# Last head pair of the forgetting attention: projection by sequence half, and half-granular readiness that lets its scores and weighting start early

A Trainium2 kernel in Tile, reviewed for correctness before it was run.

## The reference

~~~python
import jax, jax.numpy as jnp
from jax import lax
import numpy as np
D_MODEL = 1024
BATCH = 1
SEQ = 1024
DEPTH = 2
A_HEADS = 4
A_KEY_DIM = 128
A_VAL_DIM = 128
A_KEY_WIDTH = A_HEADS * A_KEY_DIM
A_WIDTH = A_HEADS * A_VAL_DIM
HGRN_CHUNK = 64
B_WIDTH = D_MODEL - A_WIDTH
B_BLOCKS = 8
B_BLOCK_DIM = B_WIDTH // B_BLOCKS
B_CONV = 4
RG_C = 8.0
C_HEADS = 16
C_HEAD_DIM = D_MODEL // C_HEADS
Q_BLOCK = 128
D_FF = 2816
FFN_CONV = 3
EPS = 1e-6
N_EVEN = (DEPTH + 1) // 2
N_ODD = DEPTH // 2
EVEN_SIZES = (A_KEY_WIDTH, A_KEY_WIDTH, A_WIDTH, A_WIDTH, B_WIDTH, B_WIDTH)
EVEN_IN = sum(EVEN_SIZES)
ODD_SIZES = (D_MODEL, D_MODEL, D_MODEL, C_HEADS)
ODD_IN = sum(ODD_SIZES)
kernel_name = 'hybrid_hgrn2_rglru_fox_convffn'
def rms_norm(x, gain):
    xf = x.astype(jnp.float32)
    y = xf * lax.rsqrt(jnp.mean(xf * xf, axis=-1, keepdims=True) + EPS)
    return (y * gain.astype(jnp.float32)).astype(x.dtype)
def split_cols(t, sizes):
    return jnp.split(t, list(np.cumsum(sizes)[:-1]), axis=-1)
def causal_dwconv(x, w, b):
    K, C = w.shape
    y = lax.conv_general_dilated(x, w[:, None, :].astype(x.dtype), window_strides=(1,),
                                 padding=[(K - 1, 0)], dimension_numbers=('NWC', 'WIO', 'NWC'),
                                 feature_group_count=C)
    return y + b.astype(x.dtype)
def hgrn2_mix(q, f_logit, v, g, lb, norm_gain):
    Bsz, T, _ = q.shape
    N = T // HGRN_CHUNK
    def heads(t, d):
        return t.reshape(Bsz, N, HGRN_CHUNK, A_HEADS, d).transpose(0, 3, 1, 2, 4)
    forget = lb + (1.0 - lb) * jax.nn.sigmoid(f_logit.astype(jnp.float32))
    qh = heads(jax.nn.silu(q.astype(jnp.float32)), A_KEY_DIM)
    kh = heads(1.0 - forget, A_KEY_DIM)
    bcum = jnp.cumsum(heads(jnp.log(forget), A_KEY_DIM), axis=3)
    vh = heads(v.astype(jnp.float32), A_VAL_DIM)
    b_last = bcum[:, :, :, -1:]
    q_dec = qh * jnp.exp(bcum)
    scores = jnp.einsum('bhnck,bhnsk->bhncs', q_dec, kh * jnp.exp(-bcum))
    causal = jnp.tril(jnp.ones((HGRN_CHUNK, HGRN_CHUNK), dtype=bool))
    scores = jnp.where(causal, scores, 0.0)
    o_intra = jnp.einsum('bhncs,bhnsv->bhncv', scores, vh)
    chunk_upd = jnp.einsum('bhnck,bhncv->bhnkv', kh * jnp.exp(b_last - bcum), vh)
    chunk_dec = jnp.exp(b_last[:, :, :, 0])
    def step(S, inp):
        dec, upd = inp
        return dec[..., None] * S + upd, S
    S0 = jnp.zeros((Bsz, A_HEADS, A_KEY_DIM, A_VAL_DIM), jnp.float32)
    _, S_prev = lax.scan(step, S0, (jnp.moveaxis(chunk_dec, 2, 0), jnp.moveaxis(chunk_upd, 2, 0)))
    S_prev = jnp.moveaxis(S_prev, 0, 2)
    o = o_intra + jnp.einsum('bhnck,bhnkv->bhncv', q_dec, S_prev)
    o = o.transpose(0, 2, 3, 1, 4).reshape(Bsz, T, A_HEADS, A_VAL_DIM)
    o = o * lax.rsqrt(jnp.mean(o * o, axis=-1, keepdims=True) + EPS)
    o = o * norm_gain.astype(jnp.float32).reshape(A_HEADS, A_VAL_DIM)
    return o.reshape(Bsz, T, A_WIDTH) * jax.nn.sigmoid(g.astype(jnp.float32))
def block_diag(x, w, b):
    xb = x.reshape(x.shape[0], x.shape[1], B_BLOCKS, B_BLOCK_DIM)
    return jnp.einsum('btni,nij->btnj', xb, w.astype(jnp.float32)).reshape(x.shape) + b.astype(jnp.float32)
def rglru_mix(x_br, y_br, conv_w, conv_b, wa, ba, wx, bx, lam):
    xf = causal_dwconv(x_br, conv_w, conv_b).astype(jnp.float32)
    r = jax.nn.sigmoid(block_diag(xf, wa, ba))
    i = jax.nn.sigmoid(block_diag(xf, wx, bx))
    log_a = -RG_C * r * jax.nn.softplus(-lam.astype(jnp.float32))
    a = jnp.exp(log_a)
    u = jnp.sqrt(-jnp.expm1(2.0 * log_a)) * (i * xf)
    def combine(left, right):
        a1, b1 = left
        a2, b2 = right
        return a1 * a2, a2 * b1 + b2
    _, h = lax.associative_scan(combine, (a, u), axis=1)
    return h * jax.nn.gelu(y_br.astype(jnp.float32))
def fox_attention(q, k, v, f_logit):
    Bsz, T, _ = q.shape
    def heads(t):
        return t.astype(jnp.float32).reshape(Bsz, T, C_HEADS, C_HEAD_DIM).transpose(0, 2, 1, 3)
    qh = heads(q) * (C_HEAD_DIM ** -0.5)
    kh, vh = heads(k), heads(v)
    c = jnp.cumsum(jax.nn.log_sigmoid(f_logit.astype(jnp.float32)), axis=1).transpose(0, 2, 1)
    outs = []
    for blk in range(T // Q_BLOCK):
        s0 = blk * Q_BLOCK
        end = s0 + Q_BLOCK
        logits = jnp.einsum('bhqd,bhkd->bhqk', qh[:, :, s0:end], kh[:, :, :end])
        logits = logits + c[:, :, s0:end, None] - c[:, :, None, :end]
        mask = (s0 + jnp.arange(Q_BLOCK))[:, None] >= jnp.arange(end)[None, :]
        p = jax.nn.softmax(jnp.where(mask, logits, -jnp.inf), axis=-1)
        outs.append(jnp.einsum('bhqk,bhkd->bhqd', p, vh[:, :, :end]))
    o = jnp.concatenate(outs, axis=2)
    return o.transpose(0, 2, 1, 3).reshape(Bsz, T, D_MODEL)
def conv_ffn(x, w_up, conv_w, conv_b, w_down):
    hid = causal_dwconv(x @ w_up, conv_w, conv_b)
    gate, val = jnp.split(hid, 2, axis=-1)
    return (jax.nn.gelu(gate) * val) @ w_down
def setup_inputs(seed: int = 0) -> dict:
    key = jax.random.key(seed)
    ks = jax.random.split(key, 20)
    f32 = jnp.float32
    nrm = jax.random.normal
    a0 = jax.random.uniform(ks[11], (N_EVEN, B_WIDTH), f32, 0.9 ** (1.0 / RG_C), 0.999 ** (1.0 / RG_C))
    return {
        'x': nrm(ks[0], (BATCH, SEQ, D_MODEL), f32),
        'norm_gains': 1.0 + 0.1 * nrm(ks[1], (DEPTH, 4, D_MODEL), f32),
        'even_w_in': nrm(ks[2], (N_EVEN, D_MODEL, EVEN_IN), f32) * D_MODEL ** -0.5,
        'hgrn_lb_logits': 0.1 * nrm(ks[3], (DEPTH + 1, A_KEY_WIDTH), f32),
        'hgrn_norm': 1.0 + 0.1 * nrm(ks[4], (N_EVEN, A_WIDTH), f32),
        'rg_conv_w': nrm(ks[5], (N_EVEN, B_CONV, B_WIDTH), f32) * B_CONV ** -0.5,
        'rg_conv_b': 0.01 * nrm(ks[6], (N_EVEN, B_WIDTH), f32),
        'rg_wa': nrm(ks[7], (N_EVEN, B_BLOCKS, B_BLOCK_DIM, B_BLOCK_DIM), f32) * B_BLOCK_DIM ** -0.5,
        'rg_ba': 0.01 * nrm(ks[8], (N_EVEN, B_WIDTH), f32),
        'rg_wx': nrm(ks[9], (N_EVEN, B_BLOCKS, B_BLOCK_DIM, B_BLOCK_DIM), f32) * B_BLOCK_DIM ** -0.5,
        'rg_bx': 0.01 * nrm(ks[10], (N_EVEN, B_WIDTH), f32),
        'rg_lambda': jnp.log(a0) - jnp.log1p(-a0),
        'even_w_out': nrm(ks[12], (N_EVEN, A_WIDTH + B_WIDTH, D_MODEL), f32) * (A_WIDTH + B_WIDTH) ** -0.5,
        'odd_w_in': nrm(ks[13], (N_ODD, D_MODEL, ODD_IN), f32) * D_MODEL ** -0.5,
        'fox_f_bias': jax.random.uniform(ks[14], (N_ODD, C_HEADS), f32, 1.0, 5.0),
        'odd_w_out': nrm(ks[15], (N_ODD, D_MODEL, D_MODEL), f32) * D_MODEL ** -0.5,
        'ffn_w_up': nrm(ks[16], (DEPTH, D_MODEL, 2 * D_FF), f32) * D_MODEL ** -0.5,
        'ffn_conv_w': nrm(ks[17], (DEPTH, FFN_CONV, 2 * D_FF), f32) * FFN_CONV ** -0.5,
        'ffn_conv_b': 0.01 * nrm(ks[18], (DEPTH, 2 * D_FF), f32),
        'ffn_w_down': nrm(ks[19], (DEPTH, D_FF, D_MODEL), f32) * D_FF ** -0.5,
    }
def reference(x, norm_gains, even_w_in, hgrn_lb_logits, hgrn_norm, rg_conv_w, rg_conv_b, rg_wa, rg_ba,
              rg_wx, rg_bx, rg_lambda, even_w_out, odd_w_in, fox_f_bias, odd_w_out,
              ffn_w_up, ffn_conv_w, ffn_conv_b, ffn_w_down):
    lb_all = jnp.cumsum(jax.nn.softmax(hgrn_lb_logits.astype(jnp.float32), axis=0), axis=0)
    for l in range(DEPTH):
        g = norm_gains[l]
        h = rms_norm(x, g[0])
        if l % 2 == 0:
            e = l // 2
            qa, fa, ia, ga, xb, yb = split_cols(h @ even_w_in[e], EVEN_SIZES)
            oa = hgrn2_mix(qa, fa, ia, ga, lb_all[l], hgrn_norm[e])
            ob = rglru_mix(xb, yb, rg_conv_w[e], rg_conv_b[e], rg_wa[e], rg_ba[e], rg_wx[e], rg_bx[e], rg_lambda[e])
            mix = jnp.concatenate([oa, ob], axis=-1).astype(h.dtype) @ even_w_out[e]
        else:
            o = l // 2
            qc, kc, vc, fc = split_cols(h @ odd_w_in[o], ODD_SIZES)
            mix = fox_attention(qc, kc, vc, fc + fox_f_bias[o]).astype(h.dtype) @ odd_w_out[o]
        x = x + rms_norm(mix, g[1])
        h = rms_norm(x, g[2])
        x = x + rms_norm(conv_ffn(h, ffn_w_up[l], ffn_conv_w[l], ffn_conv_b[l], ffn_w_down[l]), g[3])
    return x
_drawn_inputs = setup_inputs
def setup_inputs(seed=0):
    import zlib
    import numpy as np
    out = dict(_drawn_inputs(seed))
    spreads = {}
    factors = {'hgrn_lb_logits': 8.0, 'rg_ba': 34.946, 'rg_bx': 25.755, 'ffn_conv_b': 4.76}
    for name, (base, spread) in spreads.items():
        noise = np.random.default_rng([zlib.crc32(name.encode()), seed]).standard_normal(out[name].shape)
        drawn = base * np.exp(spread * noise) if base else spread * noise
        out[name] = __import__('jax').numpy.asarray(drawn.astype(out[name].dtype))
    for name, factor in factors.items():
        out[name] = (out[name] * factor).astype(out[name].dtype)
    return out
~~~

## The kernel before

This version passed the check below.

Parts that the change does not touch are left out, as marked.

~~~python
from contextlib import ExitStack
import concourse.bass as bass
import concourse.tile as tile
from concourse import mybir
from concourse.masks import make_identity
from concourse._compat import with_exitstack
F32 = mybir.dt.float32
F32R = mybir.dt.float32r
I32 = mybir.dt.int32
BF16 = mybir.dt.bfloat16
U8 = mybir.dt.uint8
AF = mybir.ActivationFunctionType
ALU = mybir.AluOpType
AX = mybir.AxisListType
PSUM = bass.MemoryType.PSUM
DRAM = bass.MemoryType.DRAM
P = 128
D = 1024
T = 1024
KT = D // P
HT = 512
NH = T // HT
DFF = 2816
FT = DFF // P
EPS = 1e-6
NEG = -3.0e38
NSLOT = 23
NHALF = 11
KEY_STEPS, SCORE_STEPS, GATE_STEPS, MIX_STEPS, OUT_STEPS = 26, 8, 14, 20, 20
NORM_STEPS, DOWN_NORM_STEPS, TURN_STEPS = ((36, 46), (36, 30)), (36, 56), 2
AHEAD = 6
HF = FT // 2
PASSES = ((0, 1), (2, 3)), ((0, 1), (2,), (3,))
# ... lines 34 to 54 left out
):
    nc = tc.nc
    act, dve, pe, pool = nc.scalar, nc.vector, nc.tensor, nc.gpsimd
    const = ctx.enter_context(tc.tile_pool(name="const", bufs=1))
    dram = ctx.enter_context(tc.tile_pool(name="dram", bufs=1, space=DRAM))
    small = ctx.enter_context(tc.tile_pool(name="small", bufs=3))
    psp = ctx.enter_context(tc.tile_pool(name="psp", bufs=2, space=PSUM))
    rawp = ctx.enter_context(tc.tile_pool(name="rawp", bufs=3))
    wp = ctx.enter_context(tc.tile_pool(name="wp", bufs=4))
    hpool = ctx.enter_context(tc.tile_pool(name="hpool", bufs=4))
# ... lines 65 to 67 left out
    def open_stage(**bufs):
# ... lines 69 to 72 left out
        for name, n in bufs.items():
            pools[name] = stage[0].enter_context(tc.tile_pool(name=name, bufs=n, reuse_waits="tile"))
# ... lines 75 to 78 left out
    def slot(name, shape=(P, D), dt=F32):
        return pools["s4"].tile(list(shape), dt, tag="s4", name=name)
    def half_slot(name, shape=(P, HT), dt=F32):
        return pools["s2"].tile(list(shape), dt, tag="s2", name=name)
    def pair_slot(name, dt=F32):
        if "pt" not in pools:
            return half_slot(name, dt=dt)
        if pair[0] is not pools["pt"] or pair[1] == 2:
            pair[:] = pools["pt"], 0, pools["pt"].tile([P, 2, HT], dt, tag="pt", name=name)
        pair[1] += 1
        return pair[2][:, pair[1] - 1]
    def bank(name):
        return psp.tile([P, HT], F32, tag="b4", name=name, bufs=4)
    def pj():
        return psp.tile([P, HT], F32, tag="pj", name="pj")
    def tr():
        return psp.tile([P, 4, P], F32, tag="tr", name="tr")
    x_rows = [x[0, t * P : (t + 1) * P, :] for t in range(8)]
    out_rows = [out[0, t * P : (t + 1) * P, :] for t in range(8)]
    mids = [
        [dram.tile([P, D], F32, tag=f"mid{i}_{t}", name=f"mid{i}_{t}") for t in range(8)]
        for i in range(3)
    ]
    hidden = [
        {
            nm: [dram.tile([P, n, HT] if n > 1 else [P, HT], F32, tag=f"{nm}_{l}_{f}", name=f"{nm}_{l}_{f}") for f in range(HF)]
# ... lines 105 to 108 left out
    started = [dram.tile([P, 2, HT], F32, tag=f"started{f}", name=f"started{f}") for f in range(AHEAD)]
    ident = const.tile([P, P], F32, name="ident")
# ... lines 111 to 124 left out
    def rsqrt(v, n, tagp):
        y = small.tile([P, n], F32, tag=f"ry{n}", name=f"ry_{tagp}")
        c = small.tile([P, n], F32, tag=f"rc{n}", name=f"rc_{tagp}")
# ... lines 128 to 145 left out
    def load_split(src, a, alloc=None):
        b = HT // a
        raw = rawp.tile([P, a, b], F32, tag="raw", name="raw")
        nc.sync.dma_start(out=raw, in_=src)
        if alloc is None:
            hl = wp.tile([P, 2, a, b], F32R, tag="hl", name="hl")
# ... lines 152 to 174 left out
    def new_half(i):
        return tuple(hpool.tile([P, KT, HT], F32R, tag="hT", name=f"h{s}{i}") for s in "hl")
    def new_h():
        return [new_half(i) for i in range(NH)]
    def rows_cols():
        return [hpool.tile([P, KT, HT], F32, tag="hT", name=f"hb{i}") for i in range(NH)]
# ... lines 181 to 187 left out
    def root(a, b):
        nv, y, c = (small.tile([P, 1], F32, tag=f"r{t}", name=f"r{t}") for t in "vyc")
# ... lines 190 to 199 left out
    def moments(n, parts):
        if n == 1:
            return root(*parts)
        ss = small.tile([P, n], F32, tag=f"m{n}", name="ss")
# ... lines 204 to 210 left out
    def norm_rows(xts, g, spare=None):
        n = len(xts)
        ss = small.tile([P, n], F32, tag=f"ss{n}", name="ss")
# ... lines 214 to 246 left out
    def tok_proj(half, tiles, wsrc, xsrc, gpost, dst, tail, early, passes=((0, 1, 2, 3),), beside=None, part=None, recent=None):
        nk = len(tiles)
        ss0 = small.tile([P, 4], F32, tag="ss0", name="ss0")
        ss1 = small.tile([P, 4], F32, tag="ss1", name="ss1")
# ... lines 251 to 334 left out
    def combined(raws, begun, busy=pool):
        a11, a12, a21, a22 = raws
        def split_of(src, eng):
            w = wp.tile([P, 2, 4, P], F32R, tag="hl", name="hl")
# ... lines 339 to 341 left out
        def mixed(eng, a, b, op):
            t = pools["ws"].tile([P, 4, P], F32, tag="ws", name="ws")
# ... lines 344 to 346 left out
        if begun:
# ... lines 348 to 350 left out
            yield split_of(mixed(busy, a11, a21, ALU.subtract), dve)
            yield split_of(mixed(dve, a12, s2, ALU.subtract), dve)
            yield split_of(a22, dve)
            return
        yield split_of(a11, pool)
        yield split_of(s1, dve)
        s2 = mixed(dve, s1, a11, ALU.subtract)
        yield split_of(s2, dve)
        yield split_of(mixed(dve, a12, s2, ALU.subtract), dve)
        yield split_of(mixed(pool, a11, a21, ALU.subtract), dve)
        yield split_of(a12, pool)
        yield split_of(a22, dve)
    def up(l, hb, load_first, begin_down):
        cw = cws[l]
        def operand(own):
            shape = [P, 2, 4, HT]
            if own:
                return pools["ops"].tile(shape, F32R, tag="ops", name="op")
            return hpool.tile(shape, F32R, tag="hT", name="op")
# ... lines 370 to 372 left out
        def raw(f, s, i, own=None):
            own = "uraw" in pools and (s == 0 or own)
            name = "uraw" if own else "raw"
            t = (pools["uraw"] if own else rawp).tile([P, 4, P], F32, tag=name, name=name)
            nc.sync.dma_start(out=t, in_=w_up[l, s * FT + f, i].rearrange("p (k c) -> p k c", k=4))
            return t
        def tap(name="tap"):
            return pools["tap"].tile([P, HT], F32, tag="tap", name=name)
        def room(name):
            tag = "cc" if name == "c" else "cy"
            return pools[tag].tile([P, T], F32, tag=tag, name=name)
        def product(o, a, b, start):
            for k in range(4):
                mm3(o, a[:, 0, k], a[:, 1, k], b[:, 0, k], b[:, 1, k], start and k == 0, k == 3, True)
                run_later()
        def conv(s, f, c):
# ... lines 389 to 401 left out
        first = [slice(0, HT), slice(HT, T)]
        order = [f + i * HF for f in range(HF) for i in range(2)]
        for n in range(0, AHEAD, 2):
            ws = [[], []]
            for i in range(2):
                for e, f in enumerate(order[n : n + 2]):
                    a = raw(f, 0, i)
                    w = wp.tile([P, 2, 4, P], F32R, tag="hl", name="hl")
# ... lines 410 to 427 left out
        def factors(n):
            f = order[n]
            raws = [raw(f, s, i, n == s == i == 1) for s in range(2) for i in range(2)]
            return combined(raws, n < AHEAD, dve if n < 2 else pool)
# ... lines 432 to 434 left out
        room2 = pools["ops"].tile([P, 2, 4, HT], F32, tag="ops", name="m")
# ... lines 436 to 443 left out
        def rest():
            for b, src in ((t1, h11), (t3, h12), (b22, h22), (t4, h21)):
                for n in range(2):
                    if b is t3:
                        dve.tensor_tensor(out=h12[n], in0=h22[n], in1=h12[n], op=ALU.subtract)
                    split_k(b, 2 * n, src[n])
                yield
        others = rest()
        def sums(n, g0, gt, c):
            f, d, s = order[n], hidden[l], c[:, first[0]]
            if f < HF:
                nc.sync.dma_start(out=d["a11"][f], in_=gt[:, first[0]])
# ... lines 456 to 486 left out
        g0 = None
        for n, f in enumerate(order):
            if n == FT - 4:
                load_first()
# ... lines 491 to 559 left out
            act.copy(c2[:, first[0]], y)
            if n == 0 or n + 1 >= AHEAD:
                ahead()
            vl = conv(1, f, c2)
# ... lines 564 to 567 left out
    def down(l, xsrc, dst, tail, primed):
# ... lines 569 to 574 left out
        def hold(b):
            held[b] = [hpool.tile([P, 8, HT], F32, tag="hT", name="wd"), None]
        def rest_of(b):
            held[b][1] = slot("we", (P, 2, HT))
            if b // 2 not in tens:
                tens[b // 2] = slot("wf", (P, 2, HT))
        def block(b, k):
# ... lines 582 to 584 left out
        def load_row(b, k):
            r0 = (b % 2 * HF + k) * P
            nc.sync.dma_start(out=block(b, k), in_=w_down[l, r0 : r0 + P, b // 2 * HT : (b // 2 + 1) * HT])
        b11, b21, b12, b22 = (lambda k, b=b: block(b, k) for b in range(4))
        rows = [(0, k) for k in (8, 9, 10)] + [(1, k) for k in (8, 9, 10)] + [(b, k) for b in (2, 3) for k in range(HF)]
        def less(out, a, b):
# ... lines 591 to 596 left out
        products = [
            (lambda k: d["a11"][k], b11, None),
            (lambda k: d["a2"][k][:, 0], b21, lambda k: less(b11(k), b12(k), b11(k))),
            (lambda k: d["s21"][k][:, 0], lambda k: t2[k], make_t2),
            (lambda k: d["s21"][k][:, 1], b11, lambda k: less(b21(k), b21(k), b22(k))),
            (lambda k: d["s4"][k], b22, lambda k: less(b12(k), b22(k), b12(k))),
            (lambda k: d["s3"][k], b12, make_t4),
        ]
        steps = [(n, k, range(4)) for n in range(6) for k in range(HF)]
        steps += [(6 + p, k, tts) for p, tts in enumerate(passes) for k in range(HF)]
        raws = {}
        def fetch(i):
# ... lines 609 to 611 left out
            if i < 4:
                r = pools["uraw"].tile([P, 4, P], F32, tag="uraw", name="ar").rearrange("p a b -> p (a b)")
            elif i % 2 or i < 8:
                r = rawp.tile([P, HT], F32, tag="raw", name="ar")
# ... lines 616 to 620 left out
        def keep(k):
            if k < 4 or last:
                if k % 4 == 0:
                    st["keep"] = hpool.tile([P, 4, 2, HT], F32R, tag="hT", name="kept")
                return st["keep"][:, k % 4]
            return slot("kept", (P, 2, HT), F32R) if k < 8 else None
        def make():
# ... lines 628 to 631 left out
            if i >= 4:
                for _ in range(2):
                    if rows:
                        b, kk = rows.pop(0)
                        if held[b] is None:
                            hold(b)
                        if kk >= 8 and held[b][1] is None:
                            rest_of(b)
                        load_row(b, kk)
                while st["fetched"] < min(i + 6, len(steps)):
                    fetch(st["fetched"])
                    st["fetched"] += 1
            if n < 6 and products[n][2]:
                products[n][2](k)
            r = raws.pop(i)
            a = st["ring"][:, i % 4] if i < 8 else st["al"][i % 4]
            w_ = r.shape[-1]
            split(a[:, 0, :w_], a[:, 1, :w_], r)
            if n > 6 and k in kept:
                w = kept[k]
            else:
                w = keep(k) if n == 6 else None
                if w is not None:
                    kept[k] = w
                else:
                    w = wp.tile([P, 2, HT], F32R, tag="hl", name="hl")
# ... lines 658 to 660 left out
        def early():
            st["ring"] = hpool.tile([P, 4, 2, HT], F32R, tag="hT", name="ring")
# ... lines 663 to 668 left out
            for _ in range(4):
                make()
                yield
        def load_first():
            hold(0)
            for k in range(8):
                load_row(0, k)
        def run():
# ... lines 677 to 679 left out
            sums = [[small.tile([P, 4], F32, tag=f"sq{h}{n}", name=f"sq{h}{n}", bufs=1) for n in range(2)] for h in range(2)]
            done = [0]
            def product(accs, start):
                n, _, tts = steps[done[0]]
                for k in range(HF):
                    a, w = made[done[0]]
                    done[0] += 1
                    while len(made) < min(done[0] + 3, len(steps)):
                        make()
                    for j, i in enumerate(tts):
                        cs = slice(j * P, (j + 1) * P)
                        mm3(accs[i], a[:, 0, cs], a[:, 1, cs], w[:, 0], w[:, 1], start and k == 0, k == HF - 1, True)
                        run_later()
            def square(h, n, i, src):
# ... lines 694 to 718 left out
            def finish(h, tts):
                cols = slice(tts[0], tts[-1] + 1)
                rs = moments(len(tts), [sums[h][n][:, cols] for n in ((1, 0) if h and last else (0, 1))])
                xts, spare = [], []
                for i, tt in enumerate(tts):
                    xt = slot("xt")
                    nc.sync.dma_start(out=xt, in_=xsrc[4 * h + tt])
                    y, r = ys[4 * h + tt], rs[:, i : i + 1]
                    if h and last:
                        for cs in (lo, hi):
                            dve.scalar_tensor_tensor(
# ... lines 730 to 757 left out
            for ps in passes:
                product(ya, False)
                for i in ps:
# ... lines 761 to 763 left out
                    else:
                        act.copy(ys[4 + i][:, lo], ya[i])
                        square(1, 0, i, ya[i])
                if primed and ps == passes[-1]:
                    primed()
                rest.append(finish(1, ps))
# ... lines 770 to 777 left out
    fgc = const.tile([P, 3, 4], F32, name="fgc")
    hvec = const.tile([P, 16], F32, name="hvec")
    vec = const.tile([P, 48], F32, name="vec")
    gcol = const.tile([P, KT], F32, name="gcol")
    sph = const.tile([P, 4], F32, name="sph")
    spn = const.tile([P, 4], F32, name="spn")
    cws = [const.tile([P, 4, 2 * FT], F32, name=f"cw{l}") for l in range(2)]
    ones = const.tile([P, P], F32, name="ones")
    fb = const.tile([16, 1], F32, name="fb")
    rh = const.tile([P, 4, 3], F32, name="rh")
    mask = const.tile([P, 4, P], U8, name="mask")
    causal = const.tile([P, HT], BF16, name="causal")
# ... lines 790 to 792 left out
    def mixer_vectors():
        lbv = vec[:, 0:12].rearrange("p (r h) -> p r h", r=3)
        mx = small.tile([P, 4], F32, tag="mx", name="mx", bufs=1)
        dve.tensor_tensor(out=mx, in0=lbv[:, 0], in1=lbv[:, 1], op=ALU.max)
        dve.tensor_tensor(out=mx, in0=mx, in1=lbv[:, 2], op=ALU.max)
        ex = small.tile([P, 3, 4], F32, tag="ex", name="ex", bufs=1)
        for i in range(3):
# ... lines 800 to 809 left out
    def decay_vectors():
        lam = vec[:, 44:48]
        e = small.tile([P, 4], F32, tag="se", name="se", bufs=1)
        a1 = small.tile([P, 4], F32, tag="sa", name="sa", bufs=1)
        a2 = small.tile([P, 4], F32, tag="sb", name="sb", bufs=1)
        dve.scalar_tensor_tensor(out=e, in0=lam, scalar=-1.0, in1=lam, op0=ALU.mult, op1=ALU.min)
        act.activation(out=e, in_=e, func=AF.Exp)
        log1p_into(sph, e, a1, a2)
        dve.tensor_scalar(out=a1, in0=lam, scalar1=-1.0, scalar2=0.0, op0=ALU.mult, op1=ALU.max)
        dve.scalar_tensor_tensor(out=sph, in0=sph, scalar=2.0, in1=a1, op0=ALU.mult, op1=ALU.add)
        dve.tensor_scalar(out=sph, in0=sph, scalar1=4.0, scalar2=None, op0=ALU.mult)
        dve.tensor_scalar(out=spn, in0=sph, scalar1=-1.0, scalar2=None, op0=ALU.mult)
    mix = [[None] * NH for _ in range(8)]
    h = new_h()
    scz = [half_slot("scz", (P, 4, P)) for _ in range(NH)]
    def masks():
        mtmp = half_slot("mtmp", (P, 2, 64))
# ... lines 827 to 837 left out
        for z in scz:
            pool.memset(z, 0.0)
    vals = [[slot("v", (P, 2, HT)) for _ in range(2)] for _ in range(NH)]
    def value(hd, half, i):
        return vals[half][i // 2][:, i % 2, hd * P : (hd + 1) * P]
    def hgrn_blocks(hd):
# ... lines 844 to 846 left out
        def both(nm):
            if nm not in tiles:
                tiles[nm] = slot(nm, (P, NH, HT))
            return tiles[nm]
        def forget(half, o):
# ... lines 852 to 856 left out
        def decays():
# ... lines 858 to 860 left out
            act.activation(out=fg, in_=fg, func=AF.Ln)
            for i in range(NH):
                cs = slice(i * HT, (i + 1) * HT)
                dve.tensor_tensor_scan(b[:, cs], rst, fg[:, cs], 0.0, ALU.mult, ALU.add)
# ... lines 865 to 871 left out
            def turn(half):
# ... lines 873 to 875 left out
                act.copy(both("kt")[:, half], kT.rearrange("p a b -> p (a b)"))
            for half in range(NH):
                after(KEY_STEPS + 2 * half, lambda half=half: turn(half))
        def query(half, o):
            q, y = both("q")[:, half], half_slot("s")
# ... lines 881 to 884 left out
        def gate(half, o):
            sg = both("sg")[:, half]
            scaled(sg, o, half)
            act.activation(out=sg, in_=sg, func=AF.Tanh, scale=0.5)
            after(SCORE_STEPS, lambda: scores(half))
        def scores(half):
            fg, k1, q, kt = (both(nm)[:, half] for nm in ("fg", "k1", "q", "kt"))
            kt = kt.rearrange("p (a b) -> p a b", b=P)
# ... lines 893 to 906 left out
            for n in range(8):
# ... lines 908 to 919 left out
                prev[0] = s
            after(8, lambda: combine(half, states))
        def combine(half, states):
            q, sg, sc = both("q")[:, half], both("sg")[:, half], scz[half]
# ... lines 924 to 937 left out
            ss = small.tile([P, 4], F32, tag="ss4", name="ss4")
# ... lines 939 to 958 left out
    def rg_x(c):
        cc = slice(c, c + 1)
        bdw = const.tile([P, 2, P], F32, tag="bdw", name="bdw")
        nc.gpsimd.dma_start(out=bdw, in_=w_gates[c].rearrange("p (a b) -> p a b", a=2))
        xfs, gas, gxs, ws = (slot(n, (P, NH, HT)) for n in ("xf", "ga", "gx", "w"))
        def conv(half, o):
            xf, y = xfs[:, half], half_slot("s")
# ... lines 966 to 968 left out
            for d in (1, 2, 3):
# ... lines 970 to 973 left out
                if half:
# ... lines 975 to 977 left out
                    )
            if not half:
                dve.tensor_copy(rh[:, c, :], o[:, HT - 3 :])
            after(GATE_STEPS, lambda: gates(half))
        def gates(half):
            for gts, w, bias in ((gas, bdw[:, 0], rba), (gxs, bdw[:, 1], rbx)):
                gp = bank("gp")
                pe.matmul(gp, w, xfs[:, half], start=True, stop=True)
                act.activation(out=gts[:, half], in_=gp, func=AF.Tanh, scale=0.5, bias=bias[:, cc])
            if not half:
                return
            ra, ix, a, w = (t.rearrange("p h c -> p (h c)") for t in (gas, gxs, xfs, ws))
# ... lines 990 to 1010 left out
    def block(evac, halves, wt, new=pj):
        for half in halves:
# ... lines 1013 to 1015 left out
            evac(half, o)
    rb = slot("rb", (P, NH, HT))
    def scaled(y, o, half):
        dve.tensor_tensor(out=y, in0=o, in1=rb[:, half], op=ALU.mult)
# ... lines 1020 to 1033 left out
    def root_squares(half, acc):
# ... lines 1035 to 1037 left out
        ss = small.tile([P, 4], F32, tag="rx", name="rx")
# ... lines 1039 to 1053 left out
    pool.memset(rst.rearrange("p (n c) -> p n c", c=64)[:, :, 0:1], 0.0)
    order = [(hgrn_blocks, hd) for hd in range(4)]
    order += [(fn, c) for c in range(4) for fn in (rg_x, rg_y)]
    with tc.manual_schedule(engines={nc.tensor.engine, nc.sync.engine}):
        accs = [half_slot("acc") for _ in range(NH)]
        ws = []
        for k in range(KT):
            ws.append(load_split(w_first[k].unsqueeze(1), 1, lambda s: slot("w0", s, F32R)))
            load_x(0, k, accs[0])
        nc.sync.dma_start(out=vec, in_=vecs)
        for half in range(NH):
            outs = [pj() if half and t < 2 else bank("py") for t in range(4)]
            hh, hl = h[half]
            groups = ((0, 1), (2, 3)) if half else (range(4),)
            for n, (ts, k) in enumerate((ts, k) for ts in groups for k in range(KT)):
                for t in ts:
                    xh, xl = (a[:, k, t * P : (t + 1) * P] for a in (hh, hl))
                    mm3(outs[t], xh, xl, ws[k][:, 0, 0], ws[k][:, 1, 0], k == 0, k == KT - 1)
                    run_later()
                if n == 4 and not half:
                    for k2 in range(KT):
                        load_x(1, k2, accs[1])
                if n == (7, 9)[half]:
                    rs, spread = root_squares(half, accs[half])
                    after((14, 14)[half], spread)
            if not half:
                mixer_vectors()
                masks()
            for t, o in enumerate(outs):
                act.mul(vals[half][t // 2][:, t % 2], o, rs[:, t : t + 1])
        for fn, i in order:
            if fn is hgrn_blocks and i == 1:
                for l in range(2):
                    nc.gpsimd.dma_start(out=cws[l], in_=conv[l].rearrange("p (j f) -> p j f", j=4))
                nc.gpsimd.dma_start(out=fb, in_=fox_bias)
                decay_vectors()
            for col, evac in fn(i):
                block(evac, range(NH), load_cols(w_mix[col]), (lambda: bank("py")) if fn is rg_y or evac.__name__ == "query" else pj)
        run_later(True)
    manual = ExitStack()
# ... lines 1094 to 1097 left out
    recent = {}
    for half in range(NH):
        tok_proj(
            half, [mix[k][half] for k in range(8)],
            lambda k, nh: w_out0[k * P : (k + 1) * P, nh * HT : (nh + 1) * HT].unsqueeze(1),
            x_rows, gpost, mids[0], tail, half == 0, passes=PASSES[0] if half else ((0, 1, 2, 3),),
            recent=recent,
        )
    h3 = [new_half(0)]
    od = [[dram.tile([P, HT], F32, tag=f"od{j}_{i}", name=f"od{j}_{i}") for i in range(NH)] for j in range(8)]
    qa = dram.tile([16, 4, T], F32, tag="qa", name="qa")
    ka = dram.tile([16, 4, T], F32, tag="ka", name="ka")
    zd = dram.tile([16, T], F32, tag="zd", name="zd")
    gs = {}
    def gate_setup():
# ... lines 1113 to 1118 left out
        wr = rawp.tile([P, KT, 16], F32, tag="raw", name="wfr")
# ... lines 1120 to 1156 left out
    def gate_rows():
# ... lines 1158 to 1160 left out
        offs = small.tile([P, 1], F32, tag="offs", name="offs", bufs=1)
# ... lines 1162 to 1173 left out
    )
    proj = {}
    bufs = {}
    def qkv_slots(par, nm):
        if (par, nm) not in bufs:
            if nm == "v":
                bufs[par, nm] = [slot("v", (P, 8, P), F32R) for _ in range(2)]
# ... lines 1181 to 1183 left out
    MINE = [slice(0, 64), slice(64, 128)]
    def evac_q(j, half, o):
        cs = slice(half * HT, (half + 1) * HT)
        q1, q2 = proj[j]["q"]
        for i in range(2):
            mine, oth = MINE[i], MINE[1 - i]
# ... lines 1190 to 1195 left out
    def evac_k(j, half, o):
        cs = slice(half * HT, (half + 1) * HT)
        k1, k2 = proj[j]["k"]
        for i in range(2):
            mine, oth = MINE[i], MINE[1 - i]
            act.copy(k1[i][mine, cs], o[mine, :])
            nc.sync.dma_start(out=k2[i][0:64, cs].bitcast(F32), in_=k1[i][mine, cs].bitcast(F32))
            dve.tensor_tensor(
                out=k1[i][oth, cs], in0=o[mine, :], in1=k1[i][mine, cs].bitcast(F32), op=ALU.subtract
            )
    def evac_v(j, half, o):
        vT = half_slot("vT")
        act.copy(vT, o)
        vs = proj[j]["v"]
        def finish():
            t = tr() if j == 7 else pj().rearrange("p (a b) -> p a b", b=P)
            for i in range(4):
                pe.transpose(t[:, i, :], vT[:, i * P : (i + 1) * P], ident)
            kb = slice(4 * half, 4 * half + 4)
            for i in range(2):
                mine, oth = MINE[i], MINE[1 - i]
                split(vs[i][:, kb, mine], vs[i][:, kb, oth], t[:, :, mine])
            if half:
                proj[j]["ready"] = True
        after(4, finish)
    EVAC = {"q": evac_q, "k": evac_k, "v": evac_v}
    COL = {"q": 0, "k": 8, "v": 16}
    def project(j, order):
        pr = proj[j] = {"ready": False, "scores": False}
        ws = {}
        def fetch(nm):
            alloc = None
            if j == 0 and nm == "v":
                alloc = lambda shape: slot("w0", shape, F32R)
            ws[nm] = load_cols(w_qkv[COL[nm] + j], alloc)
            pr[nm] = qkv_slots(j % 2, nm)
        if j == 0:
            for nm in "qkv":
                fetch(nm)
            yield
        for nm, half in order:
            if nm not in ws:
                fetch(nm)
            o = bank("pr") if j == 0 and nm == "q" else pj()
            for _ in proj_steps(o, ws[nm], h3, half):
                run_later()
                yield
            EVAC[nm](j, half, o)
            if nm == "k" and half:
                pr["scores"] = True
                if j:
                    aug(j)
    def aug(j):
        for nm, src in (("q", qa), ("k", ka)):
            for i in range(2):
                nc.sync.dma_start(out=proj[j][nm][1][i][64:68, :].bitcast(F32), in_=src[2 * j + i])
    GORD = [(0, 0), (1, 3), (0, 1), (1, 2), (1, 1), (0, 2), (1, 0), (0, 3)]
    GLAST = [(0, 0), (1, 1), (1, 0), (0, 1), (1, 3), (0, 2), (1, 2), (0, 3)]
    LOOK, LOOKLAST = 3, 6
    def attention():
        groups = [(j, i, g4) for j in range(8) for i, g4 in (GORD if j < 7 else GLAST)]
        units, pieces = [], []
        for gi, (j, i, g4) in enumerate(groups):
            first = len(units)
            units += [(gi, u) for u in range(g4 + 1)]
            for b in (2 * g4, 2 * g4 + 1):
                for c0 in range(0, (b + 1) * P, HT):
                    pieces.append([first - (LOOK if j < 7 else LOOKLAST), gi, b, c0])
        nxt, cnt = 10**9, 0
        for pc in reversed(pieces):
            st_ = min(pc[0], nxt)
            if st_ == nxt and cnt == 2:
                st_ -= 1
            cnt = cnt + 1 if st_ == nxt else 1
            nxt = pc[0] = st_
        prs = [{} for _ in groups]
        outs = {}
        pend = []
        def score(gi, b, c0):
            j, i, g4 = groups[gi]
            q1, q2 = (proj[j]["q"][n][i] for n in range(2))
            k1, k2 = (proj[j]["k"][n][i] for n in range(2))
            nk = (b + 1) * P
            qs = slice(b * P, nk)
            st = prs[gi].setdefault(b, {})
            if c0 == 0:
                st["nm"] = small.tile([P, 2], F32, tag="nm", name="nm", bufs=6)
                st["sm"] = small.tile([P, 1], F32, tag="sm", name="sm", bufs=6)
                if b == 1:
                    st["p"] = prs[gi][0]["room"][:, P : 3 * P]
                else:
                    st["room"] = st["p"] = slot("pl") if b >= 4 else half_slot("ps")
# ... lines 1288 to 1298 left out
            )
            if not last:
                return
            least = nm[:, 1:2] if c0 else nm[:, 0:1]
# ... lines 1303 to 1305 left out
        def turn_unit(gi, u):
            j, i, g4 = groups[gi]
            pr = [prs[gi][2 * g4 + e2]["p"] for e2 in range(2)]
            last = u == g4
            t = tr().rearrange("p a b -> p (a b)")
            kb = 2 * u
            for e2 in range(2):
                pe.transpose(t[:, e2 * P : e2 * P + P], pr[e2][:, kb * P : kb * P + P], ident)
            n = 256
            for e2 in ((1,) if last else (0, 1)):
                pe.transpose(t[:, n : n + P], pr[e2][:, kb * P + P : kb * P + 2 * P], ident)
                n += P
            pt = pools["pt"].tile([P, 2, HT], F32R, tag="pt", name="pt")
            split(pt[:, 0, :n], pt[:, 1, :n], t[:, :n])
            return gi, u, pt, n
        def weigh_unit(gi, u, pt, n):
            j, i, g4 = groups[gi]
            v = proj[j]["v"][i]
            mine, oth = MINE[i], MINE[1 - i]
            last = u == g4
            kb = 2 * u
            if u == 0:
                outs[gi] = bank("o").rearrange("p (s c) -> p s c", s=2)
            o = outs[gi]
            pe.matmul(o, v[:, kb, :], pt[:, :, 0:256], start=(u == 0), stop=False, skip_group_check=True)
            oc = o[:, :, 128:256] if last else o
            pe.matmul(oc, v[:, kb + 1, :], pt[:, :, 256:n], start=False, stop=last, skip_group_check=True)
            if last:
                ot = half_slot("ot", (P, 256))
                act.copy(ot[mine, :], o[oth, 0])
                for s in range(2):
                    dve.tensor_tensor(out=ot[mine, :], in0=o[mine, s], in1=ot[mine, :], op=ALU.add)
                c0 = 256 * (g4 % 2)
                nc.sync.dma_start(out=od[j][g4 // 2][mine, c0 : c0 + 256], in_=ot[mine, :])
        at = 0
        for n in range(len(units) + 1):
            while at < len(pieces) and pieces[at][0] <= n:
                _, gi, b, c0 = pieces[at]
                at += 1
                yield groups[gi][0], "s", n
                score(gi, b, c0)
            if n < len(units):
                yield groups[units[n][0]][0], "t", n
                pend.append(turn_unit(*units[n]))
            if len(pend) == 2 or n == len(units):
                yield groups[pend[0][0]][0], "w", n
                weigh_unit(*pend.pop(0))
    ms = [[None] * 8 for _ in range(NH)]
    part = []
    EARLY = 2
    def load_mix(half, j):
        m = ms[half][j] = slot("m1", (P, 2, HT), F32R)
        oj = rawp.tile([P, HT], F32, tag="raw", name="oj")
        nc.sync.dma_start(out=oj, in_=od[j][half])
        act.copy(m[:, 0], oj)
        pool.tensor_tensor(out=m[:, 1], in0=oj, in1=m[:, 0].bitcast(F32), op=ALU.subtract)
    def out1(k, nh):
        return w_out1[k * P : (k + 1) * P, nh * HT : (nh + 1) * HT].unsqueeze(1)
    def early_out():
        turns = [(t0, k) for t0 in (0, 2) for k in range(7)]
        ready = []
        def fetch():
            t0, k = turns[len(ready)]
            if t0 == 0:
                load_mix(0, k)
            ready.append(load_split(out1(k, 1), 1))
        for _ in range(EARLY):
            fetch()
        for n, (t0, k) in enumerate(turns):
            if k == 0:
                acc = [pj() for _ in range(2)]
            if len(ready) < len(turns):
                fetch()
            w, m = ready[n], ms[0][k]
            for i in range(2):
                ah, al = (m[:, e, (t0 + i) * P : (t0 + i + 1) * P] for e in range(2))
                mm3(acc[i], ah, al, w[:, 0, 0], w[:, 1, 0], k == 0, k == 6)
                yield
            if k == 6:
                y = slot("part", (P, 2, HT))
                for i in range(2):
                    act.copy(y[:, i], acc[i])
                    part.append(y[:, i])
    def fill():
        for j in range(1, 8):
            yield from project(j, [(nm, half) for nm in "qkv" for half in range(NH)])
        for _ in early_out():
            run_later()
            yield
    filler = fill()
    done = [0]
    def more(n=1):
        for _ in range(n):
            if next(filler, 0) == 0:
                return False
            done[0] += 1
        return True
    first = project(0, [(nm, half) for half in range(NH) for nm in "qkv"])
    g3 = []
    def tail_attention(ts, xts, spare):
        if not g3:
            g3.extend(gain_bcast(1, 0))
        hts = norm_rows(xts, g3, spare)
        if ts[0] < 4:
            turn_later(
                ts, hts, h3, DOWN_NORM_STEPS[ts[0] // 2], lambda: bank("tp").rearrange("p (a b) -> p a b", b=P), 1
            )
            return None
# ... lines 1414 to 1418 left out
            ahead, between = ((4, 0), (18, 0))[ts[0] // 6]
            for _ in range(ahead):
                next(first)
            for fn in turns(ts, hts, h3):
                fn()
                for _ in range(between):
                    next(first)
            if ts[0] == 6:
                gate_logits(0)
        return turn
    ffn(0, h2, mids[0], mids[1], tail_attention, lambda: next(first))
    gate_logits(1)
    gate_sums()
    for _ in first:
        pass
    run_later(True)
    gate_rows()
    aug(0)
    more(12)
    first_turn = True
    credit, rate, cur = 0.0, 0.0, -1
    for j, kind, n in attention():
        pos = n - 20 * (n // 20)
        if n // 20 > cur:
            cur = n // 20
            rate = max((48 * (cur + 1) if cur < 7 else 374) - done[0], 0) / 54.0
        credit += rate if pos < 17 else (0.75 if cur < 7 else rate)
        while credit >= 1.0:
            credit -= 1.0
            more()
        if kind == 't' and first_turn:
            first_turn = False
            more(6)
        while j not in proj or not proj[j]["ready" if kind == "w" else "scores"]:
            if not more():
                break
    while more():
        pass
    run_later(True)
    low[0] = False
    h4 = rows_cols()
    gpost = gain_bcast(1, 1)
    tail = tail_to(h4, gain_bcast(1, 2))
    load_mix(0, 7)
    recent = {}
    for half in range(NH):
        tok_proj(
            half, ms[half], out1, mids[1], gpost, mids[2], tail, half == 0,
            beside=(lambda k: load_mix(1, k)) if half == 0 else None,
            part=part if half == 0 else None, passes=PASSES[0] if half else ((0, 1, 2, 3),),
            recent=recent,
        )
    ffn(1, h4, mids[2], out_rows, lambda *_: None)
    manual.close()
    stage[0].close()
_INS = [
# ... lines 1475 to 1477 left out
_OUTS = [((1, 1024, 1024), "float32")]
# ... lines 1479 to 1516 left out
def kernel(**inputs):
    import numpy as _np
    import concourse.bacc as _bacc
    import concourse.tile as _tile
    from concourse import mybir as _mybir
    from concourse.bass_utils import run_bass_kernel_spmd as _run
    nc = _bacc.Bacc("TRN2", target_bir_lowering=False, num_devices=1)
    arrays, args = {}, []
    laid = _layout(inputs)
    for name in _INS:
        a = _np.ascontiguousarray(laid[name])
        arrays[f"in_{name}_dram"] = a
        args.append(nc.dram_tensor(f"in_{name}_dram", a.shape, _mybir.dt.from_np(a.dtype), kind="ExternalInput").ap())
    for i, (shape, dtype) in enumerate(_OUTS):
        dt = _mybir.dt.from_np(_np.dtype(dtype))
        args.append(nc.dram_tensor(f"out_{i}_dram", shape, dt, kind="ExternalOutput").ap())
# ... lines 1533 to 1538 left out
~~~

## The change

The projections for the last head pair (`j == 7`) are reordered so that q, k and v of the first 512 tokens come before those of the second 512. The `ready` and `scores` flags become counts of finished halves. Groups with `g4` 0 or 1, which `GLAST` places first, may then start once half 0 is projected. The pacing target for the seventh period (`cur == 6`) drops from 336 to 318 steps, so projection work spills into the last period and keeps the tensor engine fed there.

~~~diff
--- before.py
+++ after.py
@@ -1214,15 +1214,15 @@
             kb = slice(4 * half, 4 * half + 4)
             for i in range(2):
                 mine, oth = MINE[i], MINE[1 - i]
                 split(vs[i][:, kb, mine], vs[i][:, kb, oth], t[:, :, mine])
-            if half:
-                proj[j]["ready"] = True
+            if half or j == 7:
+                proj[j]["ready"] = 1 + half
         after(4, finish)
     EVAC = {"q": evac_q, "k": evac_k, "v": evac_v}
     COL = {"q": 0, "k": 8, "v": 16}
     def project(j, order):
-        pr = proj[j] = {"ready": False, "scores": False}
+        pr = proj[j] = {"ready": 0, "scores": 0}
         ws = {}
         def fetch(nm):
             alloc = None
             if j == 0 and nm == "v":
@@ -1240,11 +1240,11 @@
             for _ in proj_steps(o, ws[nm], h3, half):
                 run_later()
                 yield
             EVAC[nm](j, half, o)
-            if nm == "k" and half:
-                pr["scores"] = True
-                if j:
+            if nm == "k" and (half or j == 7):
+                pr["scores"] = 1 + half
+                if j and half == (j < 7):
                     aug(j)
     def aug(j):
         for nm, src in (("q", qa), ("k", ka)):
             for i in range(2):
@@ -1341,15 +1341,15 @@
         for n in range(len(units) + 1):
             while at < len(pieces) and pieces[at][0] <= n:
                 _, gi, b, c0 = pieces[at]
                 at += 1
-                yield groups[gi][0], "s", n
+                yield groups[gi], "s", n
                 score(gi, b, c0)
             if n < len(units):
-                yield groups[units[n][0]][0], "t", n
+                yield groups[units[n][0]], "t", n
                 pend.append(turn_unit(*units[n]))
             if len(pend) == 2 or n == len(units):
-                yield groups[pend[0][0]][0], "w", n
+                yield groups[pend[0][0]], "w", n
                 weigh_unit(*pend.pop(0))
     ms = [[None] * 8 for _ in range(NH)]
     part = []
     EARLY = 2
@@ -1387,9 +1387,10 @@
                     act.copy(y[:, i], acc[i])
                     part.append(y[:, i])
     def fill():
         for j in range(1, 8):
-            yield from project(j, [(nm, half) for nm in "qkv" for half in range(NH)])
+            order = [(half, nm) for half in range(NH) for nm in "qkv"]
+            yield from project(j, [(nm, half) for half, nm in (order if j == 7 else sorted(order, key=lambda e: "qkv".index(e[1])))])
         for _ in early_out():
             run_later()
             yield
     filler = fill()
@@ -1436,21 +1437,21 @@
     aug(0)
     more(12)
     first_turn = True
     credit, rate, cur = 0.0, 0.0, -1
-    for j, kind, n in attention():
+    for (j, _, g4), kind, n in attention():
         pos = n - 20 * (n // 20)
         if n // 20 > cur:
             cur = n // 20
-            rate = max((48 * (cur + 1) if cur < 7 else 374) - done[0], 0) / 54.0
+            rate = max((48 * (cur + 1) if cur < 6 else 318 if cur == 6 else 374) - done[0], 0) / 54.0
         credit += rate if pos < 17 else (0.75 if cur < 7 else rate)
         while credit >= 1.0:
             credit -= 1.0
             more()
         if kind == 't' and first_turn:
             first_turn = False
             more(6)
-        while j not in proj or not proj[j]["ready" if kind == "w" else "scores"]:
+        while j not in proj or proj[j]["ready" if kind == "w" else "scores"] < 1 + g4 // 2:
             if not more():
                 break
     while more():
         pass
~~~

## The check

The check is the build for the chip, then a run in the instruction-level simulator with its race detector on. The run must end, and the outputs must be finite and agree with the reference within bounds. The ways it can end:

A. it passes
B. a data race: two accesses to the same memory (SBUF, PSUM or DRAM) that nothing orders, a PSUM bank conflict among them
C. a semaphore race: a wait that different increments can meet, or an increment or clear that is not ordered with a wait and can change what the wait sees
D. deadlock or hang: instructions wait on each other for ever, whether the build finds the cycle, the simulator stops, or the run times out
E. NaN or inf turns up in an output or on the way
F. wrong values: finite, but they differ from the reference by more than the check allows
G. a read of memory that was never written or still holds another tile's data, or an access out of bounds
H. the build refuses the kernel: no space, an operand or instruction that the hardware rules do not allow, or a check of the builder such as low-precision accumulation
I. the chip stops the program with an error

## The review, before the run

**Weight slots (`hl`), the highest risk.** `wp` is opened with `bufs=4`. `load_split` allocates `wp.tile([P, 2, a, b], F32R, tag="hl")` with `b = HT // a`, so one tile holds the high and low parts of 512 weights per partition.

A q, k or v column block is 1024 × 128, which is 8 × 128 = 1024 weights per partition. One `load_cols` therefore needs two `hl` tiles. Its body is not shown, but the `[P, a, b]` raw tile of 512 elements leaves no other size.

The old order for every `j >= 1` was q0 q1 k0 k1 v0 v1. A weight pair was finished with before the pair after next was needed, so four slots sufficed.

The new order for `j == 7` is q0 k0 v0 q1 k1 v1. `ws[nm]` is fetched once and used for both halves:
- q weights take 2 slots and stay live until q1.
- k weights take 2 slots and stay live until k1. All four slots are now held.
- v weights need 2 more slots, and v0 comes before q1.

Live demand is 6 against 4. The split that first writes the v weights waits for the q tiles to be released. That release waits for the q1 matmuls. Those follow the v0 matmuls, which wait for the v weights. This is a cycle.

Reordering cannot break it. The earlier mixer section fixes tensor-engine order with `manual_schedule`; the `manual` stack, opened in elided lines and closed after the last FFN, appears to do the same here. Even without that, v0 and q1 both take `pj()` accumulators, and tiles of one tag are first written in code order.

`j == 0` already uses this half-major order. It avoids the problem with `if j == 0 and nm == "v"` and `alloc = lambda shape: slot("w0", shape, F32R)`, which puts v outside `wp`. The diff does not extend that condition to `j == 7`.

**q/k/v buffers shared with `j == 5`.** Both have parity 1. The v0 write moves to about step 288 + 24 + 4 = 316. The last weighing for `j == 5` is traced near unit 120–121, around step 288–295. Writes still follow reads in trace order, so this is safe.

**`aug(7)`.** `half == (j < 7)` fires at half 1 for `j` 1–6 and at half 0 for `j == 7`, once each. It writes rows 64:68 over all columns. Its sources `qa` and `ka` were finished before attention started, and the evacuation code shown writes k2 rows 0:64 only. Safe.

**Readiness.** Groups with `g4` 0 and 1 read keys and queries below 512, and `g4` 2 and 3 need both halves. `1 + g4 // 2` is right. For `j < 7` the flags jump from 0 to 2, which satisfies both thresholds. `ready` is set after the `split` is traced, so the dependency is recorded.

**PSUM.** For `j == 7` the v transpose uses `tr()`, so it does not compete with the open `pj()` accumulator of q1 or with the two held by `early_out`. Safe.

**Pacing.** The filler has 7 × 48 = 336 projection steps plus 28 early-output steps, 364 in all, under the target of 374. At 318, half 0 (step 312) and its delayed `finish` (about 316) are covered. Otherwise the `while` loop advances the filler.

**`od` reads.** `load_mix(0, 6)` comes only after step 336, in the last period, when the pair-6 output writes are already traced. Safe.

**Numerics and shapes.** The arithmetic and slices are unchanged. The stable `sorted` call reproduces the old order for `j < 7`.

**Least trusted place.** `fetch` in `project` for `j == 7`, nm `"v"`: a third pair of `hl` tiles while two pairs are still live in a four-slot pool. The cycle should be found when the build allocates slots.

Chances: A 5%, B 1%, C 1%, D 89%, E 0.5%, F 1.5%, G 1%, H 1%, I 0%.

Forecast: D.

## The result

The version deadlocked.

~~~text
DeadlockException: Deadlock detected!
Tile raw_14342 (needed by I-14343, InstDMACopy from kernel.py::149) is waiting for a slot of tag 'raw' (without tag= or offset=, a tile's tag is its name) of pool 'rawp' (bufs=3); all of that tag's slots are held by oj_14338, raw_13826, raw_13831.
Tile hl_13828 (needed by I-13829, InstTensorCopy from kernel.py::154) is waiting for a slot of tag 'hl' (without tag= or offset=, a tile's tag is its name) of pool 'wp' (bufs=4); all of that tag's slots are held by hl_13532, hl_13537, hl_13647, hl_13652.
If the tiles on a line above must be live at the same time, raise bufs= for their tag or give some of them another tag.
  line 1534, in kernel: with _tile.TileContext(nc) as tc:
~~~

## The repair

A later version passed the same check. Against the failing version:

~~~diff
--- before.py
+++ after.py
@@ -1228,28 +1228,28 @@
             if j == 0 and nm == "v":
                 alloc = lambda shape: slot("w0", shape, F32R)
             ws[nm] = load_cols(w_qkv[COL[nm] + j], alloc)
             pr[nm] = qkv_slots(j % 2, nm)
         if j == 0:
             for nm in "qkv":
                 fetch(nm)
             yield
         for nm, half in order:
-            if nm not in ws:
-                fetch(nm)
+            if nm not in ws or (j == 7 and (nm, half) == ("q", 1)):
+                ws[nm] = load_cols(w_qkv[COL[nm] + j]) if nm in ws else fetch(nm) or ws[nm]
             o = bank("pr") if j == 0 and nm == "q" else pj()
             for _ in proj_steps(o, ws[nm], h3, half):
                 run_later()
                 yield
             EVAC[nm](j, half, o)
-            if nm == "k" and (half or j == 7):
+            if (nm, half) in ((("k", 0), ("q", 1)) if j == 7 else (("k", 1),)):
                 pr["scores"] = 1 + half
-                if j and half == (j < 7):
+                if j and nm == "k":
                     aug(j)
     def aug(j):
         for nm, src in (("q", qa), ("k", ka)):
             for i in range(2):
                 nc.sync.dma_start(out=proj[j][nm][1][i][64:68, :].bitcast(F32), in_=src[2 * j + i])
     GORD = [(0, 0), (1, 3), (0, 1), (1, 2), (1, 1), (0, 2), (1, 0), (0, 3)]
     GLAST = [(0, 0), (1, 1), (1, 0), (0, 1), (1, 3), (0, 2), (1, 2), (0, 3)]
     LOOK, LOOKLAST = 3, 6
     def attention():
@@ -1382,20 +1382,20 @@
                 mm3(acc[i], ah, al, w[:, 0, 0], w[:, 1, 0], k == 0, k == 6)
                 yield
             if k == 6:
                 y = slot("part", (P, 2, HT))
                 for i in range(2):
                     act.copy(y[:, i], acc[i])
                     part.append(y[:, i])
     def fill():
         for j in range(1, 8):
-            order = [(half, nm) for half in range(NH) for nm in "qkv"]
-            yield from project(j, [(nm, half) for half, nm in (order if j == 7 else sorted(order, key=lambda e: "qkv".index(e[1])))])
+            order = [(nm, 0) for nm in "qkv"] + [(nm, 1) for nm in "vkq"]
+            yield from project(j, order if j == 7 else [(nm, half) for nm in "qkv" for half in range(NH)])
         for _ in early_out():
             run_later()
             yield
     filler = fill()
     done = [0]
     def more(n=1):
         for _ in range(n):
             if next(filler, 0) == 0:
                 return False
~~~

## Which parts matter

Each of these was run through the same check:

- only the part of the repair at lines 1237 to 1238 (from `if nm not in ws:`) of the failing version: deadlocked, as before
- only the part of the repair at lines 1244 to 1246 (from `if nm == "k" and (half or j == 7):`) of the failing version: deadlocked, as before
- only the part of the repair at lines 1391 to 1392 (from `order = [(half, nm) for half in range(NH) for nm in "qkv"]`) of the failing version: deadlocked, as before
- the repair without its part at lines 1237 to 1238 (from `if nm not in ws:`) of the failing version: deadlocked, as before
- the repair without its part at lines 1244 to 1246 (from `if nm == "k" and (half or j == 7):`) of the failing version: gave wrong values ("output 0 (1, 1024, 1024): relative error 4.527e-02 (under 2e-2 is asked for); farthest at (0, 1016, 367): -0.35032927989959717 for 1.2447808980941772")
- the repair without its part at lines 1391 to 1392 (from `order = [(half, nm) for half in range(NH) for nm in "qkv"]`) of the failing version: deadlocked, as before

## Why

**The fault.** `fill` gives `j == 7` the order q0 k0 v0 q1 k1 v1. `project` loads each weight once (`if nm not in ws: fetch(nm)`) and uses it for both halves. The weights land in `wp`, opened with `bufs=4`.

**Tile numbers.** `load_cols` is left out, but the numbers show its size. `hl_13532` and `hl_13537` are five apart, and so are `hl_13647` and `hl_13652`. `raw_13826` and `raw_13831`, the raw tiles loaded around the waiter `hl_13828`, are five apart too. This fits two `load_split` calls, hence two `hl` tiles, per weight block.

**Code order.** For `j == 7` it runs as follows:
1. The q pair is written, then the q0 matmuls.
2. The k pair is written, then the k0 matmuls.
3. The v pair is written, then the v0 matmuls.
4. The q1, k1 and v1 matmuls.

The last readers of the q pair and the k pair (q1 and k1) lie after v0. At v0 six tiles are live and four slots exist.

**The `hl` cycle.** The holders come first in code order: the q pair (13532, 13537) and the k pair (13647, 13652). The waiter `hl_13828`, the first v tile, follows. Its first write needs a slot that only q1 or k1 can release. The v0 matmuls need that write. The q1 and k1 products cannot overtake v0, because all three take `pj()` accumulators and tiles of one tag are first written in code order.

**The `raw` line.** It comes later. `raw_13826` and `raw_13831` stay held because their splits need the v tiles. The v load is the last weight load before `early_out`, whose first fetch does `load_mix` and then `load_split`. This matches `oj_14338` followed by `raw_14342`, whose DMA is line 149. Why `oj_14338` is still held is not settled by what is printed. The `hl` cycle stands without it.

**The repair.** Two parts remove the deadlock, and neither does so alone.
- The order at lines 1391 to 1392 becomes q0 k0 v0 v1 k1 q1. Alone it still holds q from q0 to q1, so v finds no slot. That run deadlocked.
- Lines 1237 to 1238 load the q weights a second time at `("q", 1)`, so the first q pair is released after q0. Alone, under the failing version's order, v takes those slots. The second q pair then waits for k1 or v1, which both come after q1. That run deadlocked too.

Together, v waits for q0 to release its slots, and the second q pair waits for v1 or k1. All of these come earlier in code order, and at most four tiles need to be live. This cures the fault: the demand really falls, and the price includes a second q load.

**The flags.** Lines 1244 to 1246 have no part in the deadlock, but the new order needs them. The failing version's line sets `scores` to 2 at k1, which now precedes q1. Without this part the run gave relative error 4.527e-02, farthest at row 1016, in the second half. The reading that fits is that scores for `g4` 2 and 3 were traced before `evac_q` wrote the second half. They would then read q left by `j == 5` in the buffers keyed by `j % 2`. No run isolates this.

For `j < 7` the repaired order equals what the stable sort gave.

Giving v another tag for `j == 7`, as `j == 0` does through `slot("w0", ...)` with its tag `s4`, or raising `bufs` of `wp` to 6, should also break the `hl` cycle. Neither was run, and whether SBUF has room, or tag `s4` a free slot, is not shown.

## On a chip

The build stops with the exception, so no program reaches a chip. The cycle is real all the same: the code needs six live tiles in four slots, and the Trainium skill's page "Debugging Trainium Hangs" names an unsatisfiable set of dependencies or semaphore waits as a cause of hangs.

## The review in hindsight

The review named the cause and the letter. The deciding step was counting live weight pairs along the new order: "Live demand is 6 against 4." It then closed the cycle through the first-write order of the `pj()` accumulators, so the argument did not hang on the left-out lines of the manual schedule. The comparison with `j == 0`, which puts v outside `wp`, was good support.

It derived two `hl` tiles per block from the tile and block shapes, and the pairs of tile numbers in the message agree.

It did not follow the blockage into `rawp` (`bufs=3`), the other line of the message. The unsplit v raws pin two of the three slots there. That is a consequence, and leaving it out cost nothing.

## What to carry to other kernels

When a loop is reordered so that operands loaded once are used in two passes, list each operand's first write and last read in the new order and compare the peak of live tiles with `bufs`. If another trip already uses that order, look for an allocation exception there that the new trip lacks. Reloading an operand frees its first slots early but needs slots again, so check that the rest of the order releases enough before the reload: here the reload alone and the new order alone each deadlocked. After reordering, set each readiness flag after the evacuation of the last product its reader needs; a flag left at the old place gave wrong values without a deadlock.
